# A change to a kernel

A Trainium2 kernel in raw Bass. Each change is traced through the code before it is run; then its result is given, and at the end why.

## The inputs

From the reference program:

~~~python
D_MODEL = 1024
BATCH = 1
SEQ = 512
DEPTH = 2
DEC_BATCH = 8
DEC_SEQ = 1
PAST_LEN = 2048
PAGE_SIZE = 128
N_A_LAYERS = DEPTH // 2
N_B_LAYERS = DEPTH - N_A_LAYERS
D_FF = 2816
HG_HEADS = 8
HG_DK = D_MODEL // HG_HEADS
HG_DV = D_MODEL // HG_HEADS
HG_CHUNK = 64
MLA_HEADS = 8
QK_NOPE = 128
QK_ROPE = 64
V_HEAD = 128
KV_RANK = 256
Q_RANK = 384
ROPE_THETA = 10000.0
Q_BLOCK = 128
EPS = 1e-6
SM_SCALE = (QK_NOPE + QK_ROPE) ** -0.5
kernel_name = 'hgrn2_mla_yoco_macaron_step'
_drawn_inputs = setup_inputs
def setup_inputs(seed: int = 0) -> dict:
    key = jax.random.key(seed)
    ks = iter(jax.random.split(key, 40))
    D = D_MODEL
    n_pages = PAST_LEN // PAGE_SIZE
    n_pool = (DEC_BATCH * n_pages * 5) // 4
    def nrm(shape, scale):
        return scale * jax.random.normal(next(ks), shape, jnp.float32)
    def gain(shape):
        return 1.0 + nrm(shape, 0.02)
    page_table = jax.random.permutation(next(ks), n_pool)[: DEC_BATCH * n_pages]
    page_table = page_table.reshape(DEC_BATCH, n_pages).astype(jnp.int32)
    return {
        'x_prompt': nrm((BATCH, SEQ, D), 1.0),
        'x_sample': nrm((DEC_BATCH, DEC_SEQ, D), 1.0),
        'c_prompt': nrm((BATCH, D), 1.0),
        'c_sample': nrm((DEC_BATCH, D), 1.0),
        'state_hgrn': nrm((N_A_LAYERS, DEC_BATCH, HG_HEADS, HG_DK, HG_DV), 0.5),
        'cache_ckv': nrm((n_pool, PAGE_SIZE, KV_RANK), 1.0),
        'cache_krope': nrm((n_pool, PAGE_SIZE, QK_ROPE), 1.0),
        'page_table': page_table,
        'w_ada': nrm((DEPTH, D, 9 * D), 0.5 * D ** -0.5),
        'b_ada': nrm((DEPTH, 9 * D), 0.02),
        'g_norm': gain((DEPTH, 3, D)),
        'w_ffn_gu': nrm((DEPTH, 2, D, 2 * D_FF), D ** -0.5),
        'w_ffn_down': nrm((DEPTH, 2, D_FF, D), D_FF ** -0.5),
        'hg_w_in': nrm((N_A_LAYERS, D, 4 * D), D ** -0.5),
        'hg_lb': nrm((N_A_LAYERS + 1, D), 0.5),
        'hg_g_out': gain((N_A_LAYERS, D)),
        'hg_w_out': nrm((N_A_LAYERS, D, D), D ** -0.5),
        'kv_w_ada': nrm((D, 2 * D), 0.5 * D ** -0.5),
        'kv_b_ada': nrm((2 * D,), 0.02),
        'kv_g_norm': gain((D,)),
        'kv_w_down': nrm((D, KV_RANK + QK_ROPE), D ** -0.5),
        'kv_g_latent': gain((KV_RANK,)),
        'kv_w_uk': nrm((KV_RANK, MLA_HEADS, QK_NOPE), KV_RANK ** -0.5),
        'kv_w_uv': nrm((KV_RANK, MLA_HEADS, V_HEAD), KV_RANK ** -0.5),
        'q_w_down': nrm((N_B_LAYERS, D, Q_RANK), D ** -0.5),
        'q_g_norm': gain((N_B_LAYERS, Q_RANK)),
        'q_w_up': nrm((N_B_LAYERS, Q_RANK, MLA_HEADS, QK_NOPE + QK_ROPE), Q_RANK ** -0.5),
        'attn_w_out': nrm((N_B_LAYERS, MLA_HEADS * V_HEAD, D), (MLA_HEADS * V_HEAD) ** -0.5),
        'g_final': gain((D,)),
    }
def setup_inputs(seed=0):
    import zlib
    import numpy as np
    out = dict(_drawn_inputs(seed))
    spreads = {}
    factors = {'cache_ckv': 5.157,
     'cache_krope': 8.0,
     'g_norm': 3.114,
     'hg_g_out': 8.0,
     'kv_g_norm': 8.438,
     'kv_g_latent': 8.012,
     'q_g_norm': 8.0,
     'g_final': 2.732,
     'kv_b_ada': 2.759}
    for name, (base, spread) in spreads.items():
        noise = np.random.default_rng([zlib.crc32(name.encode()), seed]).standard_normal(out[name].shape)
        drawn = base * np.exp(spread * noise) if base else spread * noise
        out[name] = __import__('jax').numpy.asarray(drawn.astype(out[name].dtype))
    for name, factor in factors.items():
        out[name] = (out[name] * factor).astype(out[name].dtype)
    return out
~~~

## The kernel

This version passes the check below. Parts that the changes do not touch are left out, as marked.

~~~python
from contextlib import ExitStack, contextmanager
import concourse.bass as bass
from concourse import mybir
F32 = mybir.dt.float32
F32R = mybir.dt.float32r
U32 = mybir.dt.uint32
I32 = mybir.dt.int32
ALU = mybir.AluOpType
ACT = mybir.ActivationFunctionType
AX_X = mybir.AxisListType.X
P = 128
D = 1024
KD = D // P
NP = 512
NS = 8
NT = NP + NS
HT = NT // 2
NX = NT + 2
HIDDEN = (slice(0, HT), slice(HT, NT))
# ... lines 20 to 25 left out
KV = 256
RK = KV // P
RQ = 384
QK = RQ // P
# ... lines 30 to 36 left out
RAW = 4
# ... lines 38 to 50 left out
K_ID, K_ROT, K_CAUS, K_COMB, K_NEW, K_END = 0, 128, 256, 384, 400, 464
# ... lines 52 to 67 left out
class Tally:
    def __init__(self):
        self.n, self.per, self.i = {}, {}, None
    def add(self, key, by=1):
        self.n[key] = self.n.get(key, 0) + by
    def at(self, key, extra=0, times=1):
        v = self.n.get(key, 0) * times + extra
        if self.i is not None and self.per.get(key, 0):
            return self.i * (self.per[key] * times) + v
        return v
    def words(self, k):
        passes = range(self.count if self.i is not None else 1)
# ... lines 80 to 83 left out
        before = dict(self.n)
# ... lines 85 to 120 left out
def build(nc, a, y_prompt, y_sample, st_prompt, st_sample, ckv_prompt, kr_prompt, ckv_sample, kr_sample):
    ctx = ExitStack()
    with ctx:
        at = [(nc.sbuf_base + 63) // 64 * 64]
        def place(name, shape, dt=F32, where=None):
            words = 1
            for s in shape[1:]:
                words *= s
            off = at[0] if where is None else where
            if where is None:
                at[0] += (4 * words + 63) // 64 * 64
            return nc.alloc_sbuf_tensor_at(name, list(shape), dt, offset=off)
# ... lines 133 to 141 left out
        def sem(name):
            return ctx.enter_context(nc.semaphore(name))
        x = place("x", [P, KD, NT])
        hn = at[0]
        hn_hi = place("hn_hi", [P, KD, NX], F32R)
        hn_lo = place("hn_lo", [P, KD, NX], F32R)
# ... lines 148 to 160 left out
        rot = cst[:, K_ROT:K_ROT + P]
# ... lines 162 to 182 left out
        ck_hi = place("ck_hi", [P, RK, NT], F32R)
        ck_lo = place("ck_lo", [P, RK, NT], F32R)
# ... lines 185 to 202 left out
        (hnb_hi, hnb_lo, hx_hi, hx_lo), e18 = group(
            ar, ("hnb_hi", [P, KD, NX], F32R), ("hnb_lo", [P, KD, NX], F32R), ("hx_hi", [P, MFA - KD, NT], F32R),
            ("hx_lo", [P, MFA - KD, NT], F32R))
        hidden_a = [(hid_hi[:, m, :], hid_lo[:, m, :]) for m in range(MFA)]
        hidden_b = ([(hn_hi[:, m, 0:NT], hn_lo[:, m, 0:NT]) for m in range(KD)]
                    + [(hx_hi[:, m, :], hx_lo[:, m, :]) for m in range(MFA - KD)])
        after_hnb = ar + (2 * 4 * KD * NX + 63) // 64 * 64
# ... lines 210 to 220 left out
        (z, zr, nat), e7 = group(
            after_hnb, ("z", [P, QK, NT], F32), ("zr", [P, NT], F32), ("nat", [P, 4, KV + ROPE], F32))
        (qz,), _ = group(hn, ("qz", [P, QK, NT], F32))
        pages_end = ar + 4 * NPG * KV
        (qc_hi, qc_lo, qn, qrz, qr, kn, vh, ukt), e8 = group(
            pages_end, ("qc_hi", [P, QK, NT], F32R), ("qc_lo", [P, QK, NT], F32R),
            ("qn", [P, 2, NT], F32), ("qrz", [P, NT], F32), ("qr", [P, 2, NT], F32), ("kn", [P, 2, NP], F32),
            ("vh", [P, 4, 2 * P], F32), ("ukt", [P, 2, RK, P], F32))
        (pp, ppt, mx, nb, rsum, rinv), e9 = group(
# ... lines 230 to 235 stand in the diff
            scr, ("srow", [P, 512], F32), ("pts", [P, 4, P], F32), ("ctr", [P, 4, 256], F32),
            ("ol_hi", [P, RK, NS, H], F32R), ("ol_lo", [P, RK, NS, H], F32R), ("qpad", [P, 2, 4, GW], F32))
# ... lines 238 to 252 left out
            ar, ("yt", [P, KD, NT], F32), ("ynat", [P, 4, D], F32), ("yns", [NS, D], F32), ("rtok", [P, 5, 2], F32))
        assert max(e0, e1, e3, e7, e8, e10, e12, e18) <= end, (ar, end, e0, e1, e3, e7, e8, e10, e12, e18)
# ... lines 255 to 260 stand in the diff
            return ap.rearrange("p (b t m) -> p b t m", t=2, m=2 ** (j - 1))[:, :, 1, :]
        def two(ap):
            return ap.rearrange("p (h n) -> p h n", h=2)
# ... lines 264 to 268 left out
        landed = [sem(f"weights_landed{r}") for r in range(RAW)]
        hi_done = sem("hi_half_written")
        split_done = sem("lo_half_written")
        slot_used = sem("slot_multiplied")
# ... lines 273 to 328 left out
        z_read = sem("latent_chunk_read")
        z_ready = sem("latent_chunk_ready")
        z_done = sem("latent_chunk_multiplied")
        lat_done = sem("latent_normed")
        rope_done = sem("rope_applied")
# ... lines 334 to 339 left out
        qr_mul = sem("rope_queries_multiplied")
        qr_copied = sem("rope_queries_copied")
# ... lines 342 to 347 stand in the diff
        nb_done = sem("row_maxima_ready")
        p_done = sem("weights_normalised")
        pt_t = sem("weights_transposed")
        pt_copied = sem("weights_t_copied")
        o_done = sem("head_values_summed")
        o_read = sem("head_values_split")
# ... lines 354 to 405 left out
        def _(sp):
            T = Tally()
            def slot(loads):
                k = T.n.get("slot", 0)
                r = k % RAW
                if k >= RAW:
                    sp.wait_ge(slot_used, T.at("slot", 1 - RAW))
# ... lines 413 to 467 left out
            for h in range(1, H):
                for g in range(2):
                    hgrn_project(h, 2 * g)
                    view, col = turns[(h - 1) // 2]
# ... lines 472 to 515 left out
        def _(pool):
# ... lines 517 to 529 left out
            pool.wait_ge(slot_used, ADA_S * ADA_FIRST + 1)
# ... lines 531 to 580 left out
            pool.wait_ge(lat_done, 2)
            pages(0)
            pool.wait_ge(o_read, H)
# ... lines 584 to 590 left out
        @block.tensor
        def _(pe):
            T = Tally()
# ... lines 594 to 601 stand in the diff
                return ps[:, 2 * m + t, 0:half.stop - half.start]
            def passes(m, t, half, wh, wl, xh, xl, start, stop):
                out = part(m, t, half)
                pe.matmul(out, wh, xh[:, half], start=start, stop=False)
                pe.matmul(out, wh, xl[:, half], start=False, stop=False)
                return pe.matmul(out, wl, xh[:, half], start=False, stop=stop)
            def tile(m, halves, wh, wl, xh, xl, start, stop):
                for t in range(2):
                    mm = passes(m, t, halves[t], wh, wl, xh, xl, start, stop)
                return mm
            def chunk(m, halves, hi, lo, col, xh, xl, kn):
                for k in range(kn):
                    mm = tile(m, halves, hi[:, k, col:col + P], lo[:, k, col:col + P], xh[:, k, :], xl[:, k, :],
                              k == 0, k == kn - 1)
                return mm
            def ada(slab):
                k0 = T.n.get("slot", 0)
                turns = LAND * (k0 // RAW + 1)
                if T.i is not None:
                    turns = T.i * (LAND * T.per["slot"] // RAW) + turns
                pe.wait_ge(landed[k0 % RAW], turns)
                if slab == 0 and (T.n.get("ada", 0) or T.i is not None):
                    pe.wait_ge(rows_copied, T.at("ada"))
                w = raw[k0 % RAW][:].rearrange("p (k n) -> p k n", k=ADA_K)
# ... lines 626 to 631 left out
                mm.then_inc(slot_used, 1)
# ... lines 633 to 652 left out
            def x_squares():
                pe.wait_ge(xsq_added, T.at("xn", KD - 1, KD - 1))
                pe.wait_ge(xsq_done, T.at("xn", KD, KD))
                for t in (1, 0):
                    c = slice(t * HT, (t + 1) * HT)
                    pe.matmul(pair[2][:, t, :], ones[:], rstd[:, c], start=True, stop=False)
                    pe.matmul(pair[2][:, t, :], ones[:], sq[:, (KD - 1) % 2, c], start=False, stop=True).then_inc(x_stats, 1)
                T.add("xn")
            def fresh_pair(hi, lo, xh, xl, stats, released=None):
                def first_half(m, k):
                    pe.wait_ge(hn_done, T.at("hn", k + 1))
# ... lines 664 to 689 left out
            def hidden(xh, xl, fresh=False, combine=False, first=False, stats=True):
# ... lines 691 to 695 left out
                if fresh:
# ... lines 697 to 699 left out
                    up_end.then_inc(slot_used, 1)
# ... lines 701 to 703 left out
                chunk(0, NORMED, hi, lo, 0, xh, xl, KD).then_inc(gate_done, 1)
# ... lines 705 to 709 left out
                chunk(1, NORMED, hi, lo, P, xh, xl, KD).then_inc(slot_used, 1)
                T.add("up")
                T.add("slot")
            def down(kn, hid):
                with T.loop(pe, 2, {"slot": 4, "lo": 4, "res": 4}):
                    for q in range(2):
                        for s in range(2):
                            hi, lo = slabs(kn, 256)
                            split()
                            if q == 0:
                                pe.wait_ge(hid_done, T.n["hid"] - (0 if s else kn))
# ... lines 721 to 732 left out
                            mm.then_inc(slot_used, 1)
# ... lines 734 to 763 left out
            def out_projection(xh, xl):
                for s in range(4):
                    hi, lo = slabs(KD, 256)
                    split()
                    for m in range(2):
                        pe.wait_ge(x_upd, T.at("res", m + 1))
                        chunk(m, HIDDEN, hi, lo, m * P, xh, xl, KD).then_inc(slot_used if m else res_done, 1)
                    T.add("slot")
                    T.add("res", 2)
            def out_tile(c, k, k0):
# ... lines 774 to 778 left out
                col = (c % 4) * P
                mm = tile(c % 2, HIDDEN, hi[:, k - k0, col:col + P], lo[:, k - k0, col:col + P], o_hi[:, k, :], o_lo[:, k, :],
                          k == k0, k == k0 + 3)
                if k == k0 + 3:
                    mm.then_inc(slot_used if c % 4 == 3 else o_part, 1)
# ... lines 784 to 796 left out
            def hgrn_step(events, q, first):
# ... lines 798 to 803 left out
                for kind, j, n in events:
                    if kind == "fresh":
# ... lines 806 to 809 left out
                        f_end.then_inc(slot_used, 1)
                        T.add("slot")
                    elif kind == "tiles":
                        for idx in range(j, j + n):
# ... lines 814 to 828 left out
                            col = (c % 2) * P
                            mm = tile(c % 2, NORMED, hi[:, k, col:col + P], lo[:, k, col:col + P], hn_hi[:, k, :],
                                      hn_lo[:, k, :], k == 0, k == 7)
                            if k == 7:
                                mm.then_inc(slot_used if c % 2 else proj_mid, 1)
# ... lines 834 to 962 left out
            slot_end.then_inc(slot_used, 1)
# ... lines 964 to 966 left out
            pe.wait_ge(z_read, 1)
            chunk(0, NORMED, hi, lo, 0, hn_hi, hn_lo, KD).then_inc(slot_used, 1)
            T.add("slot")
            pe.wait_ge(z_read, 3)
            def latent_rows(t):
# ... lines 972 to 975 left out
                for r in range(RK):
                    pe.transpose(o[:, r * P:(r + 1) * P], z[:, r, s], ident)
                pe.transpose(o[:, KV:KV + ROPE], kr2[0:ROPE, s], ident[0:ROPE, 0:ROPE]).then_inc(nat_t, 1)
            def latents(m):
                if m == 0:
                    sum_squares(RK, 2, tq)
                elif m == 1:
                    pe.wait_ge(z_ready, 3)
                    pe.wait_ge(lat_done, 1)
                    for t in range(2):
                        mm = pe.matmul(pair[2][:, t, :], rot, zr[:, t * HT:(t + 1) * HT], start=True, stop=True)
                    mm.then_inc(z_done, 1)
                elif m == 2:
                    pe.wait_ge(rope_done, 1)
# ... lines 990 to 996 left out
            for s, n in ((0, 2), (1, 1)):
                hi, lo = slabs(KD, 256 if s == 0 else P)
                split()
# ... lines 1000 to 1003 left out
                else:
                    pe.wait_ge(z_read, 4)
# ... lines 1006 to 1035 stand in the diff
                    for r in range(RK):
                        o = ps[:, 4 + b, (2 * s + r) * P:(2 * s + r + 1) * P]
                        pe.matmul(o, hi[:, r, s * P:(s + 1) * P], ident_r[:], start=True, stop=False)
                        mm = pe.matmul(o, lo[:, r, s * P:(s + 1) * P], ident_r[:], start=False, stop=True)
# ... lines 1040 to 1055 stand in the diff
                hi, lo = slabs(RK, 256)
                split()
                if hp:
                    pe.wait_ge(q_copied[1], hp + 1)
                else:
                    pe.wait_ge(z_read, 5)
                for c in range(4):
                    o = ps[:, 2 + c // 2, (c % 2) * 256:(c % 2) * 256 + 256]
                    for r in range(RK):
                        th, tl = ck_hi[:, r, c * P:(c + 1) * P], ck_lo[:, r, c * P:(c + 1) * P]
# ... lines 1066 to 1068 left out
                mm.then_inc(slot_used, 1)
                T.add("slot")
            def sample_queries(hp):
                b = T.n["att"] % 2
                pe.wait_ge(att_read[b], T.at(f"att{b}", 1))
                pe.wait_ge(ukt_copied, hp + 1)
                pe.wait_ge(q_copied[1], hp + 1)
# ... lines 1076 to 1083 stand in the diff
                T.add(f"att{b}")
# ... lines 1085 to 1095 stand in the diff
                for u in range(len(units) + 3):
                    if u == 2 and hp:
                        head_values(hp)
                    if u < 8:
                        s, t = units[u]
# ... lines 1101 to 1111 stand in the diff
                        pe.wait_ge(p_done, w + 1)
                        if w >= 2:
                            pe.wait_ge(pt_copied, w - 1)
# ... lines 1115 to 1117 left out
                    if u >= 3:
                        s, t = units[u - 3]
                        w = 8 * hp + u - 3
                        pe.wait_ge(pt_copied, w + 1)
                        if u == 3:
                            pe.wait_ge(vh_copied, hp + 1)
                        for c in range(t + 1):
                            mm = pe.matmul(ps[:, 2 * s, t * P:(t + 1) * P], vh[:, c, s * P:(s + 1) * P],
                                           ppt[:, w % 2, c * P:(c + 1) * P], start=(c == 0), stop=(c == t))
                        if t == 3:
                            mm.then_inc(o_done, 1)
            pe.wait_ge(o_read, H)
            pe.wait_ge(qd_ready, 1)
            pe.matmul(ps[:, 3, 0:NS * H], dup[:], qrs[:].rearrange("p b h -> p (b h)"), start=True, stop=True
                      ).then_inc(qd_made, 1)
            def new_scores():
                for b in range(NS):
                    o = ps[0:H, 7, b:b + 1]
                    for r in range(RK):
# ... lines 1137 to 1139 left out
            def turn(b, g):
                q, n, bank = b % 3, 4 * b + g, 4 * (g % 2)
# ... lines 1142 to 1147 left out
                for p in range(4):
                    for r in range(RK):
                        c = (4 * g + p) * KV + r * P
                        pe.transpose(ps[:, bank + r, p * P:(p + 1) * P], pg[q][:, c:c + P], ident)
                for p in range(2):
                    c = (4 * g + 2 * p) * ROPE
                    mm = pe.transpose(ps[:, bank + 2, p * P:(p + 1) * P], pgk[q][:, c:c + P], ident)
# ... lines 1155 to 1221 left out
            for h in range(H):
                o = ps[:, 0, h * NS:(h + 1) * NS]
                for r in range(RK):
                    wh, wl = hi[:, r, h * P:(h + 1) * P], lo[:, r, h * P:(h + 1) * P]
# ... lines 1226 to 1228 left out
            mm.then_inc(slot_used, 1)
# ... lines 1230 to 1255 left out
        def _(act):
            T = Tally()
            def split_hi():
                k = T.n.get("split", 0)
                if k == SLOTS:
                    return
                n = T.words(k)
                if n:
                    r = k % RAW
                    turns = LAND * (k // RAW + 1)
                    if T.i is not None:
                        turns = T.i * (LAND * T.per["split"] // RAW) + turns
                    act.wait_ge(landed[r], turns)
                    act.activation(w_hi[:, r, 0:n], raw[r][:, 0:n], ACT.Copy).then_inc(hi_done, 1)
                T.add("split")
            def ada(slab):
                split_hi()
                if slab == ADA_S - 1:
                    act.wait_ge(slot_used, T.at("slot", 1))
                    if T.n.get("ada", 0) or T.i is not None:
                        act.wait_ge(comb_done, T.at("ada"))
                    act.activation(rows[:], ps[:, 6, 0:ADA_W], ACT.Copy).then_inc(rows_copied, 1)
# ... lines 1278 to 1286 left out
            def take_root(n, out, dst):
                act.wait_ge(stats_done, T.at("sq"))
                act.activation(two(dst), pair[out], ACT.Sqrt, scale=1.0 / (n * P), bias=eps[:, 0:1]).then_inc(root_done, 1)
# ... lines 1290 to 1297 left out
            def x_root_of():
                act.wait_ge(x_stats, T.at("xn", 1, 2))
                act.activation(root8[:], ps[:, 5, NP - HT:HT], ACT.Sqrt, scale=1.0 / D, bias=eps[:, 0:1]).then_inc(x_root_s, 1)
                act.wait_ge(x_stats, T.at("xn", 2, 2))
                act.activation(two(root[:]), pair[2], ACT.Sqrt, scale=1.0 / D, bias=eps[:, 0:1]).then_inc(x_root, 1)
                T.add("xn")
            def scaled(c, xh):
# ... lines 1305 to 1307 left out
                act.activation(xh[:, c, 0:NP], x[:, c, 0:NP], ACT.Copy, scale=amod[:, c, 0:1]).then_inc(aff_done, 1)
# ... lines 1309 to 1356 left out
            def hgrn_step(events, q, h):
# ... lines 1358 to 1362 left out
                for kind, j, n in events:
# ... lines 1364 to 1385 left out
                    elif kind == "finish" and j == 3:
# ... lines 1387 to 1389 left out
                        hn = 0 if h is None else h + 1
# ... lines 1391 to 1428 left out
                    elif kind == "vt":
                        src, done, count, read = att()
                        act.wait_ge(done, count)
                        act.activation(vn[:].rearrange("p c k -> p (c k)"), src, ACT.Copy).then_inc(read, 1)
                    elif kind == "kt":
                        src, done, count, read = att()
                        act.wait_ge(done, count)
                        act.activation(kn_n[:].rearrange("p c k -> p (c k)"), src, ACT.Copy).then_inc(read, 1)
# ... lines 1437 to 1444 left out
                    elif kind == "out":
                        src, done, count, read = att()
                        act.wait_ge(done, count)
                        act.activation(og[:, bass.ds(h, 1), 0:NP], src.unsqueeze(1), ACT.Copy).then_inc(read, 1)
                    elif kind == "outs":
# ... lines 1450 to 1454 left out
                        act.activation(og[:, bass.ds(h, 1), NP:NT], src[:, 0:NS].unsqueeze(1), ACT.Copy).then_inc(read, 1)
# ... lines 1456 to 1475 left out
            act.activation(vec[:], ps[:, 5, 0:NVEC], ACT.Copy).then_inc(start_c, 1)
            act.activation(bias[:, 0:C_L1], ps[:, 5, 128:128 + C_L1], ACT.Copy).then_inc(start_c, 1)
            act.activation(bias[:, C_L1:NMOD], ps[:, 5, 256:256 + NMOD - C_L1], ACT.Copy).then_inc(start_c, 1)
# ... lines 1479 to 1503 left out
            def biased(n, dst):
                act.wait_ge(z_read, n + 1)
# ... lines 1506 to 1518 left out
            squares(RK, lambda c: z[:, c, :], tq)
            def latents(m):
                if m == 0:
                    take_root(RK, 2, tn[:, 1, :])
                for t in {2: (0, 1), 3: (2, 3, 4)}.get(m, ()):
# ... lines 1524 to 1526 left out
                    act.activation(dst, ps[0:n, 4 + t % 2, 0:KV + ROPE], ACT.Copy).then_inc(nat_read, 1)
            ffn(1, 0, hnb_hi, False, latents)
            split_hi()
            x_root_of()
            split_hi()
            for c in range(QK):
# ... lines 1533 to 1535 left out
            squares(QK, lambda c: qz[:, c, :], sq)
            def att():
                b = T.n.get("att", 0) % 2
# ... lines 1539 to 1556 stand in the diff
                act.activation(vh[:].rearrange("p (a c) n -> p a (c n)", a=2), ps[:, 2:4, :], ACT.Copy).then_inc(vh_copied, 1)
# ... lines 1558 to 1572 stand in the diff
                if hp == 0:
                    head_values(hp)
                    for c in range(QK):
# ... lines 1576 to 1587 stand in the diff
                        n = (u % 4 + 1) * P
                        if w >= 3:
                            act.wait_ge(pt_t, w - 2)
# ... lines 1591 to 1594 left out
                    if u >= 2:
                        w = 8 * hp + u - 2
# ... lines 1597 to 1602 stand in the diff
                if g % 2 == 0:
                    act.activation(cts[:, g, :, :], ps[:, bank:bank + 2, :], ACT.Copy).then_inc(ct_copied_a, 1)
                else:
                    act.activation(ctr[:, g, :], ps[:, bank + 2, 0:256], ACT.Copy).then_inc(ct_copied_a, 1)
# ... lines 1607 to 1610 left out
            def weights_t(b):
                act.wait_ge(pts_t, b + 1)
                act.activation(pts[:].rearrange("p c n -> p (c n)"), ps[:, 7, :], ACT.Copy).then_inc(pts_copied, 1)
# ... lines 1614 to 1623 left out
            split_hi()
# ... lines 1625 to 1645 left out
        def _(dve):
            T = Tally()
            def link(ins):
                ins.then_inc(chain, 1)
                T.add("chain")
                dve.wait_ge(chain, T.at("chain"))
            def split_lo(part=None):
                k = T.n.get("split", 0)
                if k == SLOTS:
                    return
                n = T.words(k)
                if n:
                    r = k % RAW
                    dve.wait_ge(hi_done, T.at("hi", 1))
                    c = {None: slice(0, n), 0: slice(0, n // 2), 1: slice(n // 2, n)}[part]
                    ins = dve.tensor_tensor(w_lo[r][:, c], raw[r][:, c], w_hi[:, r, c], ALU.subtract)
                    if part != 0:
                        ins.then_inc(split_done, 1)
                        T.add("hi")
                if part != 0:
                    T.add("split")
# ... lines 1667 to 1713 left out
            def scaled(c, xh, xl):
                dve.wait_ge(aff_done, T.at("hn", c + 1))
                dve.scalar_tensor_tensor(xl[:, c, 0:NP], x[:, c, 0:NP], amod[:, c, 0:1], xh[:, c, 0:NP], ALU.mult,
                                         ALU.subtract).then_inc(hn_done, 1)
# ... lines 1718 to 1733 left out
            def hidden(m, hid, col=None, fresh=None):
# ... lines 1735 to 1743 left out
                dve.tensor_tensor(two(sg[:, b, :]), pair[0], two(rstd[:]), ALU.mult).then_inc(gate_read, 1)
                dve.wait_ge(slot_used, T.at("slot", 1))
# ... lines 1746 to 1748 left out
                dve.tensor_tensor(two(hf[:]), pair[1], two(rstd[:]), ALU.mult).then_inc(up_read, 1)
# ... lines 1750 to 1755 left out
            def residual(c, m, done=None):
                if done is not None:
                    dve.wait_ge(*done)
                elif m == 0:
                    T.add("even")
                    dve.wait_ge(res_done, T.at("even"))
                else:
                    dve.wait_ge(slot_used, T.at("slot", 1))
# ... lines 1764 to 1791 left out
            def ffn(l, j, gate_base, hid, fresh=None, following=None, col=0, beside=None):
                due = None
                for half, mn in ((0, MFA), (1, MFB)):
                    rounds = ADA_ROUNDS[l, j][half]
                    for n in range(rounds):
# ... lines 1797 to 1802 left out
                        due, col = col, col + 8
# ... lines 1804 to 1851 left out
            def hgrn_step(events, q, h, hnext, ada_col=None):
# ... lines 1853 to 1857 left out
                for kind, j, n in events:
                    if kind in ("tiles", "fresh"):
# ... lines 1860 to 1863 left out
                        for c in range(4):
                            if not j < 8 * (c + 1) <= j + n:
                                continue
                            if c == 0:
# ... lines 1868 to 1871 left out
                                dve.tensor_tensor(two(qs[:, 1 - q, :]), pair[0], two(rstd[:]), ALU.mult).then_inc(q_read, 1)
                            elif c == 1:
                                dve.wait_ge(slot_used, T.at("slot", 1))
                                link(column(1, 1))
                                dve.tensor_scalar(bcol[:, 2:3], bcol[:, 1:2], -1.0, None, ALU.mult)
                                dve.tensor_tensor(two(s1[:]), pair[1], two(rstd[:]), ALU.mult).then_inc(f_read, 1)
                                T.add("slot")
                            elif c == 2:
                                dve.wait_ge(proj_mid, T.at("proj", 2, 2))
                                column(3, 0)
                                dve.tensor_tensor(two(vv[:, 1 - q, :]), pair[0], two(rstd[:]), ALU.mult).then_inc(i_read, 1)
                            else:
                                dve.wait_ge(slot_used, T.at("slot", 1))
                                column(4, 1)
                                dve.tensor_tensor(gg[:, bass.ds(hnext, 1), :].rearrange("p a (h n) -> p (a h) n", h=2),
                                                  pair[1], two(rstd[:]), ALU.mult).then_inc(g_read, 1)
# ... lines 1888 to 2051 left out
            def latent(n, dst, m):
                if m == 0 and n in (0, 3):
                    dve.wait_ge(z_done, 1 + 2 * (n // 3))
                else:
                    dve.wait_ge(slot_used, T.at("slot", 1))
# ... lines 2057 to 2060 left out
                dve.tensor_tensor(two(dst), pair[m], two(rstd[:]), ALU.mult).then_inc(z_read, 1)
# ... lines 2062 to 2075 left out
            cos, sin = cossin[:, 0, :], cossin[:, 1, :]
            def latents(m):
                if m == 0:
# ... lines 2079 to 2082 left out
                    dve.tensor_copy(cnew[:], z[:, 0:RK, NP:NT]).then_inc(lat_done, 1)
                elif m == 1:
# ... lines 2085 to 2089 left out
                    dve.tensor_tensor(kr2[:], kr2[:], tn[:, 0, :], ALU.add).then_inc(rope_done, 1)
# ... lines 2091 to 2100 left out
            split_lo()
# ... lines 2102 to 2105 left out
            for c in range(QK):
                dve.scalar_tensor_tensor(qz[:, c, :], qz[:, c, :], vec[:, V_Q + c:V_Q + c + 1], tn[:, 1, :],
                                         ALU.mult, ALU.mult).then_inc(qz_normed, 1)
            dve.wait_ge(qz_normed, QK)
            for c in range(QK):
                dve.wait_ge(qc_rounded, c + 1)
                ins = dve.tensor_tensor(qc_lo[:, c, :], qz[:, c, :], qc_hi[:, c, :], ALU.subtract)
            ins.then_inc(lat_done, 1)
            split_lo()
            T.add("slot")
            def att():
                b = T.n.get("att", 0) % 2
# ... lines 2118 to 2124 left out
            def queries(hp):
                split_lo()
                T.add("slot")
                dve.wait_ge(qr_copied, hp + 1)
                dve.wait_ge(rot_mul, hp + 1)
# ... lines 2130 to 2136 stand in the diff
                ins.then_inc(rope_done, 1)
            for hp in range(4):
                queries(hp)
                if hp:
                    split_lo()
# ... lines 2142 to 2145 left out
                for s in range(2):
                    for r in range(RK):
                        dve.tensor_copy(ql[:, r, :, 2 * hp + s], src[:, (2 * s + r) * NS:(2 * s + r + 1) * NS])
# ... lines 2149 to 2155 stand in the diff
                        w = 8 * hp + u
                        t = u % 4
                        src, done, count, read = att()
# ... lines 2159 to 2172 left out
                        last_bank = exp_bank
                    if u in (7, 8):
                        s = 0 if u == 7 else 1
                        h = 2 * hp + s
                        dve.wait_ge(o_done, h + 1)
# ... lines 2178 to 2183 stand in the diff
            def sequence_queries(b):
                q = b % 2
                if b >= 2:
                    dve.wait_ge(sc_mul, b - 1)
                dve.tensor_copy(qpad[:, q, 0:RK, 0:H], ql[:, :, b, :])
                for e in range(2):
                    rp = slice(e * ROPE, (e + 1) * ROPE)
                    ins = dve.tensor_copy(qpad[rp, q, RK + e, 0:H], qdup[rp, b, :])
                ins.then_inc(qs_ready, 1)
            def copy_pages(b, g):
                bank = 4 * (g % 2)
                dve.wait_ge(ct_t, 4 * b + g + 1)
                if g % 2 == 0:
                    dve.tensor_copy(ctr[:, g, :], ps[:, bank + 2, 0:256]).then_inc(ct_copied_d, 1)
                else:
                    dve.tensor_copy(cts[:, g, :, :], ps[:, bank:bank + 2, :]).then_inc(ct_copied_d, 1)
# ... lines 2200 to 2227 left out
            dve.tensor_tensor(dm[:, 0:CG, :], by_group(0), fan(tm[:]), ALU.subtract).then_inc(diff_done, 1)
# ... lines 2229 to 2244 left out
            dve.wait_ge(slot_used, T.at("slot", 1))
# ... lines 2246 to 2248 left out
            dve.tensor_tensor(hn_lo[:, :, NP:NT], heads, hn_hi[:, :, NP:NT], ALU.subtract).then_inc(os_split, 1)
# ... lines 2250 to 2308 left out
~~~

## The check

Each version is built for the chip and then run in the instruction-level simulator with its race detector on. The run must end, and the outputs must be finite and agree with the reference within bounds. A version can fail by a data race, a semaphore race, a deadlock, NaN or inf, wrong values, a read of memory that it has not written, or a refusal by the build. The simulator fills memory that was never written with NaN and refuses most reads of bytes that still belong to an earlier tile.

## Change 1, to the kernel above

~~~diff
--- before.py
+++ after.py
@@ -230,6 +230,10 @@
             scr, ("pp", [P, 3, NP], F32), ("ppt", [P, 2, NP], F32), ("mx", [P, 32], F32), ("nb", [P, 32], F32),
             ("rsum", [P, 32], F32), ("rinv", [P, 32], F32))
         tn_m = place("tn_m", [P, NT], F32, scr)
+        last_row = 4 * (KD - 1) * NX
+        kn_b = [place("kn_b0", [P, NP], F32, hn + last_row),
+                place("kn_b1", [P, NP], F32, hn + (4 * KD * NX + 63) // 64 * 64 + last_row)]
+        keys_of = [[kn[:, s, :] for s in range(2)], [kn_b[s][:] for s in range(2)]]
         (pg0, pg1, cts), e10 = group(
             ar, ("pg0", [P, RUN * KV], F32), ("pg1", [P, RUN * KV], F32), ("cts", [P, 4, RK, 512], F32))
         (srow, pts, ctr, ol_hi, ol_lo, qpad), e11 = group(
@@ -255,6 +259,7 @@
         assert max(e2, e4, e13) <= ar and e6 <= scr, (ar, scr, e2, e4, e9, e11, e6)
         ps = ctx.enter_context(nc.psum_tensor("ps", [P, 8, 512], F32))
         pair = [ps[:, 2 * b:2 * b + 2, 0:HT] for b in range(4)]
+        odd, even = ps[:, 1:4:2, 0:HT], ps[:, 0:4:2, 0:HT]
         def later(ap, j):
             if j == 0:
                 return ap
@@ -342,6 +347,7 @@
         rot_mul = sem("rope_queries_rotated")
         q_mul = sem("first_head_query_multiplied")
         q_copied = [sem(f"head_query_copied{j}") for j in range(2)]
+        key_mul = sem("keys_multiplied")
         kn_copied = sem("keys_copied")
         ukt_copied = sem("key_weights_t_copied")
         vh_copied = sem("values_copied")
@@ -594,8 +600,8 @@
             def split():
                 T.add("lo")
                 pe.wait_ge(split_done, T.at("lo"))
-            def slabs(kn, width):
-                b = T.n.get("slot", 0) % RAW
+            def slabs(kn, width, ahead=0):
+                b = (T.n.get("slot", 0) + ahead) % RAW
                 return (w_hi[:, b, 0:kn * width].rearrange("p (k n) -> p k n", k=kn),
                         w_lo[b][:, 0:kn * width].rearrange("p (k n) -> p k n", k=kn))
             def part(m, t, half):
@@ -1006,30 +1012,61 @@
                     slot_end = chunk(0, NORMED, hi, lo, 0, hnb_hi, hnb_lo, KD)
                 slot_end.then_inc(slot_used, 1)
                 T.add("slot")
-            def queries(hp):
+            def first_queries():
                 hi, lo = slabs(QK, 384)
                 split()
-                if hp:
-                    pe.wait_ge(o_read, 2 * hp - 1)
-                else:
-                    pe.wait_ge(kn_copied, 1)
-                    pe.wait_ge(lat_done, 2)
+                pe.wait_ge(kn_copied, 1)
+                pe.wait_ge(lat_done, 2)
                 chunk(0, HIDDEN, hi, lo, 2 * P, qc_hi, qc_lo, QK).then_inc(qr_mul, 1)
-                if hp:
-                    pe.wait_ge(o_read, 2 * hp)
-                else:
-                    pe.wait_ge(vh_copied, 1)
+                pe.wait_ge(vh_copied, 1)
                 chunk(1, HIDDEN, hi, lo, 0, qc_hi, qc_lo, QK).then_inc(q_mul, 1)
-                pe.wait_ge(qr_copied, hp + 1)
+                pe.wait_ge(qr_copied, 1)
                 for t in range(2):
                     mm = pe.matmul(pair[0][:, t, :], rot, qrz[:, t * HT:(t + 1) * HT], start=True, stop=True)
                 mm.then_inc(rot_mul, 1)
-                pe.wait_ge(q_copied[0], hp + 1)
+                pe.wait_ge(q_copied[0], 1)
                 chunk(1, HIDDEN, hi, lo, P, qc_hi, qc_lo, QK).then_inc(slot_used, 1)
                 T.add("slot")
-            def keys(hp):
-                hi, lo = slabs(RK, 256)
-                split()
+            def query_half(t, bank, hi, lo, col):
+                for k in range(QK):
+                    mm = passes(t, bank, HIDDEN[t], hi[:, k, col:col + P], lo[:, k, col:col + P], qc_hi[:, k, :], qc_lo[:, k, :],
+                                k == 0, k == QK - 1)
+                return mm
+            def rope_half(t):
+                hi, lo = slabs(QK, 384)
+                if t == 0:
+                    split()
+                mm = query_half(t, 1, hi, lo, 2 * P)
+                if t:
+                    mm.then_inc(qr_mul, 1)
+            def key_half(hp, s):
+                hi, lo = slabs(RK, 256, 1)
+                if s == 0:
+                    split()
+                    pe.wait_ge(qr_copied, hp + 1)
+                key_products(ps[:, 2 * s + 1, :], hi, lo, s).then_inc(key_mul, 1)
+            def key_products(o, hi, lo, s):
+                for r in range(RK):
+                    wh, wl = hi[:, r, s * P:(s + 1) * P], lo[:, r, s * P:(s + 1) * P]
+                    pe.matmul(o, wh, ck_hi[:, r, 0:NP], start=(r == 0), stop=False)
+                    pe.matmul(o, wh, ck_lo[:, r, 0:NP], start=False, stop=False)
+                    mm = pe.matmul(o, wl, ck_hi[:, r, 0:NP], start=False, stop=(r == 1))
+                return mm
+            def queries(hp):
+                hi, lo = slabs(QK, 384)
+                for t in range(2):
+                    mm = pe.matmul(pair[3][:, t, :], rot, qrz[:, t * HT:(t + 1) * HT], start=True, stop=True)
+                mm.then_inc(rot_mul, 1)
+                pe.wait_ge(kn_copied, hp + 1)
+                for t in range(2):
+                    mm = query_half(t, 1, hi, lo, 0)
+                mm.then_inc(q_mul, 1)
+                pe.wait_ge(o_read, 2 * hp)
+                for t in range(2):
+                    mm = query_half(t, 0, hi, lo, P)
+                mm.then_inc(slot_used, 1)
+                T.add("slot")
+            def key_weights(hi, lo):
                 b = T.n.get("att", 0) % 2
                 pe.wait_ge(att_read[b], T.at(f"att{b}", 1))
                 for s in range(2):
@@ -1040,16 +1077,13 @@
                 mm.then_inc(att_done[b], 1)
                 T.add("att")
                 T.add(f"att{b}")
-                if hp:
-                    pe.wait_ge(rope_done, hp + 2)
-                else:
-                    pe.wait_ge(z_read, 6)
+            def first_keys():
+                hi, lo = slabs(RK, 256)
+                split()
+                key_weights(hi, lo)
+                pe.wait_ge(z_read, 6)
                 for s in range(2):
-                    for r in range(RK):
-                        wh, wl = hi[:, r, s * P:(s + 1) * P], lo[:, r, s * P:(s + 1) * P]
-                        pe.matmul(ps[:, s, :], wh, ck_hi[:, r, 0:NP], start=(r == 0), stop=False)
-                        pe.matmul(ps[:, s, :], wh, ck_lo[:, r, 0:NP], start=False, stop=False)
-                        mm = pe.matmul(ps[:, s, :], wl, ck_hi[:, r, 0:NP], start=False, stop=(r == 1))
+                    mm = key_products(ps[:, s, :], hi, lo, s)
                 mm.then_inc(slot_used, 1)
                 T.add("slot")
             def head_values(hp):
@@ -1076,8 +1110,11 @@
                 pe.wait_ge(rope_done, hp + 2)
                 for s in range(2):
                     for r in range(RK):
-                        pe.matmul(ps[:, 4 + b, (2 * s + r) * NS:(2 * s + r + 1) * NS], ukt[:, s, r, :], qn[:, s, NP:NT],
-                                  start=True, stop=True)
+                        mm = pe.matmul(ps[:, 4 + b, (2 * s + r) * NS:(2 * s + r + 1) * NS], ukt[:, s, r, :], qn[:, s, NP:NT],
+                                       start=True, stop=True)
+                if hp:
+                    mm.then_inc(slot_used, 1)
+                    T.add("slot")
                 pe.matmul(ps[0:ROPE, 4 + b, 4 * NS:5 * NS], ident[:, ROPE:P], qr[:, 1, NP:NT], start=True, stop=True
                           ).then_inc(att_done[b], 1)
                 T.add("att")
@@ -1085,11 +1122,12 @@
             for hp in range(4):
                 if hp:
                     queries(hp)
-                keys(hp)
-                if hp == 0:
+                    key_weights(*slabs(RK, 256))
+                else:
+                    first_keys()
                     sum_squares(QK, 3)
                     head_values(hp)
-                    queries(hp)
+                    first_queries()
                 sample_queries(hp)
                 pe.wait_ge(kn_copied, hp + 1)
                 units = [(s, t) for s in range(2) for t in range(4)]
@@ -1101,11 +1139,16 @@
                         n = (t + 1) * P
                         b = T.n["att"] % 2
                         pe.wait_ge(att_read[b], T.at(f"att{b}", 1))
-                        pe.matmul(ps[:, 4 + b, 0:n], qn[:, s, t * P:(t + 1) * P], kn[:, s, 0:n], start=True, stop=False)
+                        pe.matmul(ps[:, 4 + b, 0:n], qn[:, s, t * P:(t + 1) * P], keys_of[hp % 2][s][:, 0:n], start=True,
+                                  stop=False)
                         pe.matmul(ps[:, 4 + b, 0:n], qr[:, s, t * P:(t + 1) * P], kr2[:, 0:n], start=False, stop=True
                                   ).then_inc(att_done[b], 1)
                         T.add("att")
                         T.add(f"att{b}")
+                    if hp < 3 and u in (4, 5):
+                        rope_half(u - 4)
+                    if hp < 3 and u in (8, 9):
+                        key_half(hp + 1, u - 8)
                     if 2 <= u <= 9:
                         s, t = units[u - 2]
                         w = 8 * hp + u - 2
@@ -1539,18 +1582,16 @@
                 T.add("att")
                 T.add(f"att{b}")
                 return ps[:, 4 + b, :], att_done[b], T.at(f"att{b}"), att_read[b]
-            def queries(hp):
-                split_hi()
+            def rope_queries(hp):
                 act.wait_ge(qr_mul, hp + 1)
                 if hp:
                     act.wait_ge(rope_done, hp + 1)
-                act.activation(two(qrz[:]), pair[0], ACT.Copy).then_inc(qr_copied, 1)
+                act.activation(two(qrz[:]), odd if hp else pair[0], ACT.Copy).then_inc(qr_copied, 1)
+            def head_queries(hp):
                 act.wait_ge(q_mul, hp + 1)
-                if hp:
-                    act.wait_ge(o_done, 2 * hp)
-                act.activation(two(qn[:, 0, :]), pair[1], ACT.Copy).then_inc(q_copied[0], 1)
+                act.activation(two(qn[:, 0, :]), odd if hp else pair[1], ACT.Copy).then_inc(q_copied[0], 1)
                 act.wait_ge(slot_used, T.at("slot", 1))
-                act.activation(two(qn[:, 1, :]), pair[1], ACT.Copy).then_inc(q_copied[1], 1)
+                act.activation(two(qn[:, 1, :]), even if hp else pair[1], ACT.Copy).then_inc(q_copied[1], 1)
                 T.add("slot")
             def head_values(hp):
                 act.wait_ge(slot_used, T.at("slot", 1))
@@ -1558,15 +1599,17 @@
                 T.add("slot")
             for hp in range(4):
                 if hp:
-                    queries(hp)
+                    split_hi()
+                    head_queries(hp)
                 split_hi()
                 if hp == 0:
                     take_root(QK, 3, tn[:, 1, :])
                 src, done, count, read = att()
                 act.wait_ge(done, count)
                 act.activation(ukt[:].rearrange("p s r k -> p (s r k)"), src, ACT.Copy).then_inc(ukt_copied, 1)
-                act.wait_ge(slot_used, T.at("slot", 1))
-                act.activation(kn[:], ps[:, 0:2, :], ACT.Copy).then_inc(kn_copied, 1)
+                if hp == 0:
+                    act.wait_ge(slot_used, T.at("slot", 1))
+                    act.activation(kn[:], ps[:, 0:2, :], ACT.Copy).then_inc(kn_copied, 1)
                 act.wait_ge(ukt_copied, hp + 1)
                 act.sem_inc(read, 1)
                 T.add("slot")
@@ -1576,12 +1619,14 @@
                         act.wait_ge(qz_normed, c + 1)
                         act.activation(qc_hi[:, c, :], qz[:, c, :], ACT.Copy).then_inc(qc_rounded, 1)
                     split_hi()
-                    queries(hp)
+                    split_hi()
+                    rope_queries(hp)
+                    head_queries(hp)
                 att()
                 for u in range(10):
                     if hp and u == 2:
                         head_values(hp)
-                    if hp and u == 4:
+                    if hp in (1, 2) and u == 4:
                         split_hi()
                     if u < 8:
                         w = 8 * hp + u
@@ -1597,6 +1642,14 @@
                         n = ((u - 2) % 4 + 1) * P
                         act.wait_ge(pt_t, w + 1)
                         act.activation(ppt[:, w % 2, 0:n], ps[:, 6 + w % 2, 0:n], ACT.Copy).then_inc(pt_copied, 1)
+                    if hp < 3 and u == 6:
+                        rope_queries(hp + 1)
+                if hp < 3:
+                    act.wait_ge(key_mul, 2 * hp + 2)
+                    act.activation(keys_of[(hp + 1) % 2][0], ps[:, 1, :], ACT.Copy)
+                    act.activation(keys_of[(hp + 1) % 2][1], ps[:, 3, :], ACT.Copy).then_inc(kn_copied, 1)
+                else:
+                    split_hi()
             def copy_pages(b, g):
                 bank = 4 * (g % 2)
                 act.wait_ge(ct_t, 4 * b + g + 1)
@@ -2130,7 +2183,7 @@
                 for s in range(2):
                     rp = slice(s * ROPE, (s + 1) * ROPE)
                     dve.tensor_tensor(qr[rp, s, :], qrz[rp, :], cos[rp, :], ALU.mult)
-                link(dve.tensor_tensor(two(tn_m[:]), pair[0], two(sin), ALU.mult))
+                link(dve.tensor_tensor(two(tn_m[:]), pair[3 if hp else 0], two(sin), ALU.mult))
                 for s in range(2):
                     rp = slice(s * ROPE, (s + 1) * ROPE)
                     ins = dve.tensor_tensor(qr[rp, s, :], qr[rp, s, :], tn_m[rp, :], ALU.add)
@@ -2149,7 +2202,7 @@
                 dve.tensor_copy(qrs[:, :, 2 * hp], qr[0:ROPE, 0, NP:NT])
                 dve.tensor_copy(qrs[:, :, 2 * hp + 1], src[0:ROPE, 4 * NS:5 * NS]).then_inc(read, 1)
                 for u in range(9):
-                    if hp and u == 4:
+                    if hp in (1, 2) and u == 4:
                         split_lo()
                         T.add("slot")
                     if u < 8:
@@ -2178,6 +2231,8 @@
                         link(dve.tensor_copy(hn_hi[:, h, 0:NP], ps[:, 2 * s, :]))
                         dve.tensor_tensor(hn_lo[:, h, 0:NP], ps[:, 2 * s, :], hn_hi[:, h, 0:NP], ALU.subtract
                                           ).then_inc(o_read, 1)
+            split_lo()
+            T.add("slot")
             link(dve.memset(qpad[:], 0.0))
             dve.wait_ge(qd_made, 1)
             link(dve.tensor_copy(qdup[:].rearrange("p b h -> p (b h)"), ps[:, 3, 0:NS * H]))
~~~

### Trace

1. Hunks, in the diff's order.
- Layout: adds `kn_b0`, `kn_b1` over row 7 of `hn_hi` and `hn_lo`; `keys_of` alternates `kn` with them.
- PSUM views: `odd` is banks 1 and 3, `even` is banks 0 and 2, 260 columns each.
- Semaphore: adds `key_mul`.
- PE: `slabs` gains `ahead`. Pairs 1 to 3 compute rope queries at u=4,5 and keys at u=8,9 of the previous pair. Rotation moves to banks 6,7, head queries to banks 1,3 and then 0,2. The key slot's release moves into `sample_queries`.
- ACT: rope copy after u=6, key copies after the unit loop, and one split moved at hp=3.
- DVE: reads the rotation from `pair[3]` and moves one split at hp=3.

2. Bytes of the new buffers. NX=522, so `last_row` = 4·7·522 = 14616. `kn_b0` spans hn+14616 to hn+16664, and the hn_hi array is 4·8·522 = 16704, a multiple of 64. Thus `kn_b0` is exactly `hn_hi[:, 7, 0:512]`, and `kn_b1` is the same row of hn_lo. Starts are multiples of 4, which suits F32. `qz` spans 3·520·4 = 6240 bytes from hn and ends before row 7. The later sample columns NP:NT lie past the 512 floats. Other groups that may lie over hn are in omitted lines.

3. Does a head's output overwrite live keys? DVE writes `hn_hi[:, h, 0:NP]` with h=7 only at hp=3, u=8, after `dve.wait_ge(o_done, h + 1)`, that is 8. PE posts the eighth at u=10, after the last read of `keys_of[1]` at u=7. Heads 0 to 6 touch other rows. Key copies go to `keys_of[(hp + 1) % 2]`: hp=0 writes the b buffers, hp=1 writes `kn`, hp=2 writes the b buffers. The former readers come before `key_mul` in PE order. The current pair reads the other buffer.

4. Index arithmetic. `passes(t, bank, HIDDEN[t], ...)` reaches `ps[:, 2*m + t, ...]` with m=t and t=bank, so bank=1 gives banks 1 and 3, bank=0 gives 0 and 2. Each holds 260 columns, and each group starts once at k=0. These match `odd` and `even`, and `two(qn[:, 0, :])` has shape [P,2,260] on the other side. Key products fill 512 columns of `ps[:, 2*s+1, :]`, one bank.

5. Banks 1 and 3 at hp=0. Bank 1 was read by DVE from `pair[0]`; `pe.wait_ge(rope_done, hp + 2)` closes that. Bank 3 was read by the ACT copy behind `q_copied[1]`. At u=4,5 PE writes 1 and 3 and raises `qr_mul` to 2. ACT waits for 2 and copies `odd`. At u=8 PE waits `qr_copied` ≥ 2 (argument hp+1=1), then overwrites both. `key_mul` reaches 2, ACT waits 2·0+2 and raises `kn_copied` to 2, and `queries(1)` waits for 2 before reusing the banks. The two ACT copies are in a strict FIFO queue, and the second carries the increment.

6. Middle pair, hp=1. `head_values(1)` at u=2 writes banks 2,3. ACT read even and odd before `q_copied[1]`, waited for in both `sample_queries` and `head_values`. ACT then reads banks 2:4 for `vh`; PE waits `vh_copied` ≥ 2 at u=3, before `rope_half(1)` touches bank 3 at u=5. Head sums use banks 0 and 2, disjoint from 1 and 3. Before banks 0,2 take the second query, `pe.wait_ge(o_read, 2 * hp)` asks for 2, the two heads of hp=0.

7. Banks 6,7 for rotation. The last transposes are read by ACT; PE at u=10 waits `pt_copied` for w=8hp+7. The rotation follows. DVE reads it, and PE does not transpose again before `rope_done` ≥ hp+2 in `sample_queries`. `qrz` may be rewritten by ACT at u=6 only after `rope_done`, which comes after DVE's `rot_mul` wait, hence after both readers. `qr` and `tn_m` (over `pp`) are written after `rot_mul`, which PE posts after the previous pair's scores and transposes.

8. Circular waits inside the units? ACT at u=6 waits for scores 6 and transpose 4, both issued by PE by u=6, then `qr_mul` from u=5. PE at u=8 waits for that ACT copy and does not first need ACT u=7. ACT u=7,8,9 then follow PE u=7 to 9, and `key_mul` comes from u=9. DVE at u=8 needs PE u=10, which needs only ACT's last `pt_copied`, posted before the key copies. No cycle appears.

9. Slot numbering, with keys0=s. After `first_keys`, `head_values(0)`, `first_queries`, PE stands at s+3, so `rope_half` uses s+3 and `ahead=1` gives s+4, the keys. `queries(1)` releases s+3, `sample_queries(1)` releases s+4, `head_values(1)` releases s+5. At u=4 PE stands at s+6 for pair 2. The release order q, k, v is unchanged; ACT waits for s+3 in `head_queries`, adds one for keys, and waits for s+5 in `head_values`. The key slab is last read by `key_weights`, before its new release. RAW=4: s+4 needs s released, s+6 needs s+2, s+7 needs s+3; all are released before PE waits.

10. Are the splits early enough? PE now needs slots s+3 and s+4 split by u=8 of hp=0, while ACT and DVE have no split inside that loop. The split trail must therefore be two slots ahead after `queries(0)`. In the old code pair hp splits at query time, key time and u=4, yet PE takes the value slab at u=2, so the lead was at least one. With one, this version would hang at u=8 of hp=0, as ACT's next split comes only after its wait on `key_mul`. With two, query time gives v1, key time gives q2 and u=4 gives k2, just before PE needs them at u=4 and u=8. The retained `hp in (1, 2) and u == 4` fits a lead of two, since hp=3 has no next keys. The lines fixing the lead (in the FFN and around 1533 and 2102) are left out, so this is supported but not closed.

11. Split totals. ACT: at hp=0 two before `rope_queries`, as before, and at hp=3 one moved after the loop. DVE: hp=3's moved after the loop, with its `T.add("slot")`. Both totals match. The value slab of hp=3 needs neither moved split, being taken at u=2 like the others.

12. `att` parity: PE still makes ten turns per pair (key weights, sample, eight scores), and ACT and DVE keep the same sequence. `ukt` is rewritten after PE's earlier reads, because ACT waits the later `att_done`. For hp>0 ACT returns the bank after its own `ukt_copied`. `qn[:, 0, :]` is rewritten after `q_mul`, posted after the previous scores, and PE rereads it behind `q_copied[1]` on the in-order ACT queue.

13. Weighing: no printed line leads to a fault. The one possible failure is a hang at the first `key_half` if the split lead is one, which the placement of splits speaks against. The riskiest new access is the key storage over row 7 of `hn_hi`/`hn_lo`, closed by `dve.wait_ge(o_done, h + 1)`. The forecast is that the version passes.

Verdict before the run: it passes the check (chance of passing: 77 in 100).

### Result

The version was refused by the build.

~~~text
AssertionError: SBUF tensor kn_b0_147 offset=47768 not aligned to 32
  line 2361, in kernel: build(nc, aps, *outs)
  line 234, in build: kn_b = [place("kn_b0", [P, NP], F32, hn + last_row),
  line 132, in place: return nc.alloc_sbuf_tensor_at(name, list(shape), dt, offset=off)
~~~

## Trying a fix

The message refuses `kn_b0` at offset 47768 because the allocator asks for a multiple of 32. The added `last_row = 4 * (KD - 1) * NX` is 4·7·522 = 14616, or 456·32 + 24. So `hn` is 47768 − 14616 = 33152, a multiple of 64, and the remainder 24 comes from `last_row` alone. `kn_b1` adds only 16704, which is 522·32, so it has the same slip. Step 2 of the trace asked only for multiples of 4. A repair needs an aligned start that still keeps 2048 bytes inside row 7 of each array. Rounding down would enter row 6. Rounding up gives 14624, and 14624 + 2048 = 16672 stays below 16704. Mending `last_row` cures both placements.

~~~diff
--- before.py
+++ after.py
@@ -231,5 +231,5 @@
             ("rsum", [P, 32], F32), ("rinv", [P, 32], F32))
         tn_m = place("tn_m", [P, NT], F32, scr)
-        last_row = 4 * (KD - 1) * NX
+        last_row = (4 * (KD - 1) * NX + 31) // 32 * 32
         kn_b = [place("kn_b0", [P, NP], F32, hn + last_row),
                 place("kn_b1", [P, NP], F32, hn + (4 * KD * NX + 63) // 64 * 64 + last_row)]
~~~

Both buffers now start at multiples of 32 and cover columns 2 to 513 of row 7. Columns 512 and 513 are sample columns; the printed code writes `hn_lo[:, :, NP:NT]` after the last pair, and `hn_hi` likely then too, so the two new columns should be free. Columns 2 to 511 keep the ordering by `o_done`. The remaining risk is what the refusal hid: the split lead of step 10, and left-out users of this storage. Chance of passing: 78 in 100.

The patched version passed the check.

The run confirms that both placements are accepted and that the kernel then finishes with right values and no reported race; it was not run on a chip. The patch cures the fault: the offset itself is legal. It gives up no overlap and no part of the change, only the exact fit over columns 0 to 511. That `hn_hi` gets its sample columns late was a guess at left-out lines.

## Why change 1 failed

The rule is the builder's: an SBUF tensor placed as here, with `nc.alloc_sbuf_tensor_at(name, list(shape), dt, offset=off)`, must have an offset that is a multiple of 32. It comes from the message.

`place` rounds only where it picks the place itself. With `where` given, `off` is passed on unchanged to `nc.alloc_sbuf_tensor_at`. Of the earlier placements, `hn = at[0]` is a rounded value, and `after_hnb` adds to `ar` a size rounded to 64; the line that sets `ar` is left out.

On a chip. The build refuses this version, so no program exists and nothing reaches a chip.

The trace in hindsight. Step 2 went wrong. It computed 14616 correctly and then wrote "Starts are multiples of 4, which suits F32." That is the Trainium skill's rule for an operand's start address (SBUF page, operand start alignment). It was taken as sufficient for placing a tensor, which is a separate check of the builder.

The printed code pointed at the gap: `place` rounds with `(4 * words + 63) // 64 * 64` when `where is None`, and the size in `after_hnb` is rounded to 64 as well, while `last_row` has no rounding. The 32-byte limit itself stands only in the message.

Step 10 left open a hang if the split lead were one slot. The patched version leaves the splits as they were and its run ended, so that hang did not occur. Step 13 was false where it said that no printed line leads to a fault, since the printed `last_row` does, and so was its forecast. It named row 7 as the riskiest access but considered only the order of its readers and writers.

To carry over. When a tensor is placed at a hand-computed SBUF offset, such as a row inside another array, take the offset modulo the builder's 32-byte alignment; alignment to the element size is not enough for the placement.
